# A change to a kernel

A Trainium2 kernel in Tile for eight cores. Each change is traced through the code before it is run; then its result is given, and at the end why.

## The inputs

From the reference program:

~~~python
D_MODEL = 1024
BATCH = 1
SEQ = 1024
DEPTH = 1
A_HEADS = 4
A_HEAD_DIM = 64
A_WIDTH = A_HEADS * A_HEAD_DIM
IDX_HEADS = 4
IDX_DIM = 64
TOPK_MAX = 256
B_GROUPS = 4
B_WIDTH = 256
B_GROUP_DIM = B_WIDTH // B_GROUPS
CHUNK = 128
C_HEADS = 4
C_HEAD_DIM = 32
C_V_DIM = 2 * C_HEAD_DIM
C_WIDTH = C_HEADS * C_V_DIM
N_BRANCH = 3
D_FF = 4 * D_MODEL
Q_BLOCK = 128
EPS = 1e-6
NEG = -1e30
IN_SIZES = (
    A_WIDTH, A_WIDTH, A_WIDTH,
    IDX_HEADS * IDX_DIM, IDX_DIM, IDX_HEADS,
    2 * B_WIDTH,
    C_HEADS * 2 * C_HEAD_DIM,
    C_HEADS * 2 * C_HEAD_DIM,
    C_WIDTH,
    N_BRANCH * D_MODEL,
)
N_IN = sum(IN_SIZES)
kernel_name = "hybrid_dsa_gmlp_diffattn_gated"
_first_inputs = setup_float32
_narrow_inputs = setup_float32
~~~

The reference program's inputs, by name, type and shape, before any split over the cores:

~~~text
x: bfloat16 [1, 1024, 1024]
attn_norm_g: bfloat16 [1, 1024]
w_in: bfloat16 [1, 1024, 5444]
idx_k_norm_g: bfloat16 [1, 64]
idx_k_norm_b: bfloat16 [1, 64]
sgu_norm_g: bfloat16 [1, 256]
sgu_norm_b: bfloat16 [1, 256]
sgu_w_s: bfloat16 [1, 4, 128, 128]
sgu_b_s: bfloat16 [1, 4, 128]
diff_lambda: bfloat16 [1, 4, 32]
diff_subln_g: bfloat16 [1, 64]
w_branch_a: bfloat16 [1, 256, 1024]
w_branch_b: bfloat16 [1, 256, 1024]
w_branch_c: bfloat16 [1, 256, 1024]
w_out: bfloat16 [1, 1024, 1024]
mlp_norm_g: bfloat16 [1, 1024]
w_ff1: bfloat16 [1, 1024, 4096]
w_ff2: bfloat16 [1, 4096, 1024]
final_norm_g: bfloat16 [1024]
~~~

## The kernel

This version passes the check below.

~~~python
import math
import numpy as np
import ml_dtypes
import concourse.bass as bass
import concourse.tile as tile
from concourse import mybir
from concourse.libnrt import PhysicalAddress, get_dma_mask_from_physical, logical_to_physical_core_id
from concourse.masks import make_identity
F32 = mybir.dt.float32
F16 = mybir.dt.float16
BF = mybir.dt.bfloat16
I16 = mybir.dt.int16
AF = mybir.ActivationFunctionType
OP = mybir.AluOpType
AX = mybir.AxisListType
ALL = [list(range(8))]
EPS = 1e-6
NEGV = -(2.0 ** 100)
UT, UK = 2.0 ** 60, 2.0 ** 80
def input_shard_spec():
    return {
        "x": (None, ("core_a", "core_b", "hbm"), None),
        "w_ff1": (None, None, "hbm"),
        "w_ff2": (None, None, "hbm"),
        "final_norm_g": ("hbm",),
    }
def kernel(tc, ins, outs):
    nc = tc.nc
    V, A, G, PE, SY = nc.vector, nc.scalar, nc.gpsimd, nc.tensor, nc.sync
    pos = np.arange(1024)
    cap_t = np.where(pos[None, :] <= pos[:, None], 16256.0, -16256.0)
    cap_d = nc.inline_tensor(cap_t.astype(ml_dtypes.bfloat16), name="cap_tbl")
    p = np.arange(128)
    tri_t = np.concatenate([np.where(p[None, :] <= p[:, None], 0.0, NEGV), np.where(p[None, :] >= p[:, None], 0.0, NEGV)], axis=1)
    tri_d = nc.inline_tensor(tri_t.astype(ml_dtypes.bfloat16), name="tri_tbl")
    from contextlib import ExitStack
    es = ExitStack()
    cp = es.enter_context(tc.tile_pool(name="cp", bufs=1))
    wp = es.enter_context(tc.tile_pool(name="wp", bufs=12))
    sp = es.enter_context(tc.tile_pool(name="sp", bufs=3))
    st = es.enter_context(tc.tile_pool(name="st", bufs=4))
    ps = es.enter_context(tc.psum_pool(name="ps", bufs=2))
    def after(ld, target):
        tc.add_manual_dep(ld.ins, target.ins.name, mybir.DependencyInfo(mybir.DependencyClass.Sync, mybir.DependencyReason.DATA), reason="order of loads")
    w_in = ins["w_in"][0]
    loads = []
    def ld(dst, src):
        i = SY.dma_start(out=dst, in_=src)
        loads.append(i)
        return i
    def throttle(n):
        if len(loads) > n:
            after(loads[-1], loads[-1 - n])
    def wt():
        return wp.tile([128, 8, 512], BF, name="w", tag="w")
    def wcols(t, o, a, b):
        return ld(t[:, :, o:o + b - a], w_in[:, a:b].rearrange("(k p) n -> p k n", p=128))
    xt = cp.tile([128, 1024], BF, name="xt")
    ld(xt[:], ins["x"][0])
    g12 = cp.tile([16, 128], BF, name="g12")
    ld(g12[0:8, :], ins["attn_norm_g"][0].rearrange("(k p) -> k p", p=128))
    ld(g12[8:16, :], ins["mlp_norm_g"][0].rearrange("(k p) -> k p", p=128))
    w_idx = wt()
    wcols(w_idx, 0, 768, 1092)
    w_qk = wt()
    wcols(w_qk, 0, 1604, 2116)
    kgb = cp.tile([128, 2], BF, name="kgb")
    for i in range(2):
        ld(kgb[64 * i:64 * i + 64, 0:1], ins["idx_k_norm_g"].rearrange("a d -> d a"))
        ld(kgb[64 * i:64 * i + 64, 1:2], ins["idx_k_norm_b"].rearrange("a d -> d a"))
    w_cv = wt()
    wcols(w_cv, 0, 2116, 2372)
    pid = SY.partition_id()
    tri = cp.tile([128, 2, 128], BF, name="tri")
    ld(tri[:], tri_d[:].rearrange("p (a b) -> p a b", a=2))
    wsg = cp.tile([128, 4, 128], BF, name="wsg")
    ld(wsg[:], ins["sgu_w_s"][0].rearrange("g t s -> t g s"))
    cap = sp.tile([128, 1024], BF, name="cap", tag="capeqn", bufs=1)
    ika = cp.tile([128, 8, 128], F16, name="ika")
    cr = cp.tile([128, 8, 128], F16, name="cr")
    yr = cp.tile([128, 8, 64], F16, name="yr")
    kva = sp.tile([128, 8, 520], F16, name="kva", tag="kva", bufs=1)
    hTa = [wp.tile([128, 8, 4, 128], F16, name="w", tag="w") for _ in range(2)]
    gs = wp.tile([128, 8, 3, 128], F16, name="w", tag="w")
    gt = cp.tile([128, 8, 384], F16, name="gt")
    gtb = gt[:].rearrange("p r (c t) -> p (r c) t", c=3)
    es.enter_context(tc.manual_schedule(engines={mybir.EngineType.PE, mybir.EngineType.Activation, mybir.EngineType.DVE, mybir.EngineType.Pool, mybir.EngineType.SP}))
    ecc = ExitStack()
    cc = ecc.enter_context(tc.collective(replica_groups=ALL, shared_outs=[ika[:], cr[:], yr[:], kva[:], hTa[0][:], hTa[1][:], gt[:]], sems=7))
    warm = cp.tile([128, 512], BF, name="warm")
    V.memset(warm[:], 0.5)
    kqT = cp.tile([128, 2, 8, 128], F16, name="kqT")
    qT = cp.tile([128, 4, 128], F16, name="qT")
    mpad = cp.tile([128, 8, 34], F16, name="mpad")
    G.memset(mpad[:], 0.0)
    G.memset(gs[:, 0, 0, 0:2], 0.0)
    wa0 = st.tile([128, 1], F32, name="wa0")
    A.activation(wa0[:], warm[:, 0:1], AF.Square)
    mhalf = cp.tile([128, 4], F32, name="mhalf")
    G.memset(mhalf[:], -0.5)
    idb = cp.tile([128, 128], BF, name="idb")
    make_identity(nc, idb[:])
    idf = cp.tile([128, 128], F16, name="idf")
    make_identity(nc, idf[:])
    ones = cp.tile([128, 1024], BF, name="ones")
    vaug = cp.tile([128, 8, 65], F16, name="vaug")
    kvm = cp.tile([128, 520], F16, name="kvm")
    def warmup(n, tag="O"):
        pw = ps.tile([128, 512], F32, name="pw", tag=tag)
        for _ in range(n):
            PE.matmul(pw[:], warm[:, 0:128], warm[:], start=True, stop=True)
    warmup(6)
    def rstd_of(ss, n, mul):
        m = st.tile([128, n], F32, name="rs_m", tag=f"rs_m{n}")
        V.tensor_scalar(m[:], ss, mul, EPS, OP.mult, OP.add)
        r = st.tile([128, n], F32, name="rs_r", tag=f"rs_r{n}")
        G.tensor_tensor(r[:], m[:], mhalf[:, 0:n], OP.pow)
        return r
    def rstd_two(s):
        m = st.tile([128, 1], F32, name="rs_m", tag="rs_m1")
        V.tensor_scalar(m[:], s[:, 0:1], s[:, 1:2], EPS, OP.add, OP.add)
        r = st.tile([128, 1], F32, name="rs_r", tag="rs_r1")
        G.tensor_tensor(r[:], m[:], mhalf[:, 0:1], OP.pow)
        return r
    def transpose4(src, ident, dt):
        t = ps.tile([128, 4, 128], dt, name="tp", tag="T")
        for k in range(4):
            PE.transpose(t[:, k, :], src[:, k * 128:(k + 1) * 128], ident[:])
        return t
    def bcast(ap, shape):
        return ap.to_broadcast(shape)
    j1 = sp.tile([128, 1024], BF, name="j1", tag="junk", bufs=1)
    s1 = st.tile([128, 2], F32, name="s1")
    A.activation(j1[:, 0:512], xt[:, 0:512], AF.Square, scale=1.0 / 32, accum_out=s1[:, 0:1])
    V.scalar_tensor_tensor(j1[:, 512:1024], xt[:, 512:1024], 1.0 / 1024, xt[:, 512:1024], OP.mult, OP.mult, accum_out=s1[:, 1:2])
    r1 = rstd_two(s1)
    tg = ps.tile([128, 16], BF, name="tg", tag="T")
    PE.transpose(tg[:], g12[:], idb[0:16, 0:16])
    gT = cp.tile([128, 16], F32, name="gT")
    A.copy(gT[:], tg[:])
    warmup(3)
    xh = sp.tile([128, 1024], F16, name="xh", tag="junk", bufs=1)
    V.tensor_scalar(xh[:], xt[:], r1[:], None, OP.mult)
    hT = cp.tile([128, 8, 128], F16, name="hT")
    th = [ps.tile([128, 5, 128], F16, name="th", tag="T") for _ in range(2)]
    for k in (5, 6, 7):
        PE.transpose(th[1][:, k - 5, :], xh[:, k * 128:(k + 1) * 128], idf[:])
    for k in range(5):
        PE.transpose(th[0][:, k, :], xh[:, k * 128:(k + 1) * 128], idf[:])
    for k in (5, 6, 7):
        A.activation(hT[:, k, :], th[1][:, k - 5, :], AF.Copy, scale=gT[:, k:k + 1])
    for a, b in ((0, 3), (3, 5)):
        V.tensor_tensor(hT[:, a:b, :], th[0][:, a:b, :], bcast(gT[:, a:b].unsqueeze(2), [128, b - a, 128]), OP.mult)
    pik = ps.tile([128, 512], F32, name="pik", tag="O")
    for k in range(8):
        PE.matmul(pik[:, 0:68], hT[:, k, :], w_idx[:, k, 256:324], start=(k == 0), stop=(k == 7))
    bst = st.tile([128, 6], F32, name="bst")
    V.bn_stats(bst[:], pik[:, 0:64])
    mv = st.tile([128, 2], F32, name="mv")
    V.bn_aggr(mv[:], bst[:])
    rk = rstd_of(mv[:, 1:2], 1, 1.0)
    piq = ps.tile([128, 512], F32, name="piq", tag="O")
    for c in range(2):
        for k in range(8):
            PE.matmul(piq[:, c * 128:c * 128 + 128], w_idx[:, k, c * 128:c * 128 + 128], hT[:, k, :], start=(k == 0), stop=(k == 7))
    qiT = cp.tile([128, 2, 128], F16, name="qiT")
    A.activation(qiT[:].rearrange("p c t -> p (c t)"), piq[:, 0:256], AF.Copy, scale=2.0 ** -6)
    kn = sp.tile([128, 2, 64], F16, name="kn", bufs=1)
    i_kn = V.tensor_scalar(kn[:], bcast(pik[:, 0:64].unsqueeze(1), [128, 2, 64]), mv[:, 0:1], rk[:], OP.subtract, OP.mult)
    tk = ps.tile([128, 128], F16, name="tk", tag="T")
    PE.transpose(tk[:], kn[:].rearrange("p a d -> p (a d)"), idf[:])
    pc = ps.tile([128, 512], F32, name="pc", tag="O")
    for k in range(8):
        PE.matmul(pc[:], hT[:, k, :], w_qk[:, k, :], start=(k == 0), stop=(k == 7))
    ikm = cp.tile([128, 128], F16, name="ikm")
    i_ikm = V.tensor_scalar(ikm[:], tk[:], kgb[:, 0:1], kgb[:, 1:2], OP.mult, OP.add)
    inc = cc.remote_dma_broadcast_einops(ika[:], ikm[:], remote_sem=cc.sems[0], repeat="R p f -> S p R f")
    cc.wait_inc(cc.sems[0], inc, acquire=[ika[:]])
    G.memset(kqT[:], 0.0)
    G.memset(kqT[32:34, 1, :, :], 256.0)
    G.memset(qT[:], 0.0)
    wi = cp.tile([128, 4], F32, name="wi")
    V.tensor_copy(wi[:], pik[:, 64:68])
    wa_ = st.tile([128, 1], F32, name="wa_")
    V.tensor_reduce(wa_[:], wi[:], AX.X, OP.max, apply_absolute_value=True)
    V.tensor_scalar(wa_[:], wa_[:], 1e-30, None, OP.max)
    wr_ = st.tile([128, 1], F32, name="wr_")
    V.reciprocal(wr_[:], wa_[:])
    V.tensor_scalar(wi[:], wi[:], wr_[:], None, OP.mult)
    dw = cp.tile([128, 4, 128], F16, name="dw")
    for h in range(4):
        i_dw = V.tensor_scalar(dw[:, h, :], idf[:], wi[:, h:h + 1], None, OP.mult)
    am2_ = st.tile([128, 2], F32, name="am2_")
    def dots(dst, h, n):
        b0 = 64 * (h % 2)
        PE.matmul(dst, qiT[b0:b0 + 64, h // 2, :], ika[b0:b0 + 64, 4 * n:4 * n + 4, :].rearrange("p r t -> p (r t)"), start=True, stop=True)
    rl = [[sp.tile([128, 2, 512], F16, name="rl", bufs=4) for _ in range(2)] for _ in range(2)]
    def wsum(n):
        psc = ps.tile([128, 512], F32, name="psc", tag="O")
        for h in range(4):
            PE.matmul(psc[:], dw[:, h, :], rl[n][h // 2][:, h % 2, :], start=(h == 0), stop=(h == 3))
        return psc
    pd = [ps.tile([128, 2, 512], F32, name="pd", tag="S") for _ in range(2)]
    for hp in range(2):
        for j in range(2):
            dots(pd[hp][:, j, :], 2 * hp + j, 0)
    pdt = [ps.tile([128, 512], F32, name="pdt", tag="T") for _ in range(2)]
    for j in range(2):
        dots(pdt[j][:], j, 1)
    i_r = A.activation(rl[0][1][:], pd[1][:], AF.Relu)
    A.activation(rl[1][0][:, 0, :], pdt[0][:], AF.Relu)
    pcv = ps.tile([128, 512], F32, name="pcv", tag="O")
    for k in range(8):
        PE.matmul(pcv[:, 0:256], hT[:, k, :], w_cv[:, k, 0:256], start=(k == 0), stop=(k == 7))
    cs = cp.tile([128, 8, 128], F16, name="cs")
    V.tensor_copy(cs[:, :, 0:32], pc[:, 0:256].rearrange("p (m d) -> p m d", m=8))
    V.tensor_copy(cs[:, :, 32:64], pc[:, 256:512].rearrange("p (m d) -> p m d", m=8))
    for c in range(2):
        i_cs = A.copy(cs[:, c:8:2, 64:128], pcv[:, 0:256].rearrange("p (m d) -> p m d", m=4))
    inc = cc.remote_dma_broadcast_einops(cr[:], cs[:], remote_sem=cc.sems[1], rearrange="R P S F -> S P R F")
    cc.wait_inc(cc.sems[1], inc, acquire=[cr[:]])
    w_uv = wt()
    after(ld(w_uv[:, 0:4, :], w_in[0:512, 1092:1604].rearrange("(k p) n -> p k n", p=128)), i_ikm)
    after(ld(cap[:], cap_d[bass.ds(pid * 128, 128), :]), i_ikm)
    uv2 = ld(w_uv[:, 4:8, :], w_in[512:1024, 1092:1604].rearrange("(k p) n -> p k n", p=128))
    after(uv2, i_dw)
    fgr = cp.tile([1, 512], BF, name="fgr")
    ld(fgr[:], ins["final_norm_g"][:].partition_broadcast(1))
    fg = cp.tile([128, 512], BF, name="fg")
    bs4 = cp.tile([4, 128], BF, name="bs4")
    ld(bs4[:], ins["sgu_b_s"][0])
    dl = cp.tile([128, 4, 32], BF, name="dl")
    ld(dl[:], ins["diff_lambda"][0].partition_broadcast(128))
    w_aq = wt()
    aq_ = wcols(w_aq, 0, 0, 512)
    w_av = wt()
    wcols(w_av, 0, 512, 768)
    vgb = cp.tile([128, 2, 256], BF, name="vgb")
    ld(vgb[:, 0, :], ins["sgu_norm_g"][0].partition_broadcast(128))
    ld(vgb[:, 1, :], ins["sgu_norm_b"][0].partition_broadcast(128))
    slg = cp.tile([128, 1], BF, name="slg")
    for i in range(2):
        ld(slg[i * 64:(i + 1) * 64, :], ins["diff_subln_g"].rearrange("a d -> d a"))
    w_gs = wt()
    ld(w_gs[:, :, 0:384], w_in[:, bass.ds(pid * 384 + 2372, 384)].rearrange("(k p) n -> p k n", p=128))
    big = []
    def big_ld(dst, src, ahead=3):
        k = dst.shape[1] // 2
        for i in range(2):
            big.append(ld(dst[:, i * k:i * k + k], src[:, i * k:i * k + k]))
            if len(big) > ahead:
                after(big[-1], big[-1 - ahead])
    def ld_br(nm):
        t = wt()
        v = t[:, 0:4, :].rearrange("p (k n) c -> p k (n c)", k=2)
        big_ld(v, ins[nm][0].rearrange("(k p) n -> p k n", p=128))
        w_br.append(v)
    w_br = []
    ld_br("w_branch_b")
    ld_br("w_branch_c")
    ld_br("w_branch_a")
    w_o = []
    for i in range(2):
        t = wt()
        big_ld(t[:], ins["w_out"][0][:, 512 * i:512 * (i + 1)].rearrange("(k p) n -> p k n", p=128))
        w_o.append(t)
    w1, w2 = [], []
    for i in range(4):
        t = wt()
        big_ld(t[:], ins["w_ff1"][0][:, 512 * i:512 * (i + 1)].rearrange("(k p) n -> p k n", p=128), 2)
        w1.append(t)
    for i in range(4):
        t = wt()
        big_ld(t[:], ins["w_ff2"][0][1024 * i:1024 * (i + 1), :].rearrange("(k p) n -> p k n", p=128), 2)
        w2.append(t)
    V.tensor_scalar(rl[0][0][:], pd[0][:], 0.0, None, OP.max)
    pd3 = ps.tile([128, 2, 512], F32, name="pd", tag="S")
    for j in range(2):
        dots(pd3[:, j, :], 2 + j, 1)
    after(aq_, A.activation(rl[1][0][:, 1, :], pdt[1][:], AF.Relu))
    sc0 = wsum(0)
    V.tensor_scalar(rl[1][1][:], pd3[:], 0.0, None, OP.max)
    V.tensor_reduce(am2_[:, 0:1], sc0[:], AX.X, OP.max, apply_absolute_value=True)
    sc1 = wsum(1)
    V.tensor_reduce(am2_[:, 1:2], sc1[:], AX.X, OP.max, apply_absolute_value=True)
    tq = ps.tile([64, 8, 128], F16, name="tq", tag="T")
    for r in range(8):
        PE.transpose(tq[:, r, :], cr[:, r, 0:64], idf[:])
    warmup(4, "T")
    for a in range(0, 8, 4):
        for c in range(2):
            A.copy(kqT[0:32, c, a:a + 4, :], tq[32 * c:32 * c + 32, a:a + 4, :])
    qcT, kcT = kqT[:, 0, :, :], kqT[:, 1, :, :]
    am = st.tile([128, 1], F32, name="am")
    V.tensor_scalar(am[:], am2_[:, 0:1], am2_[:, 1:2], 1e-30, OP.max, OP.max)
    V.tensor_scalar(am[:], am[:], 1.0 / 16000, None, OP.mult)
    ar = st.tile([128, 1], F32, name="ar")
    V.reciprocal(ar[:], am[:])
    key = cp.tile([128, 1024], I16, name="key")
    for n, sc in ((0, sc0), (1, sc1)):
        V.scalar_tensor_tensor(key[:, 512 * n:512 * n + 512], sc[:], ar[:], cap[:, 512 * n:512 * n + 512], OP.mult, OP.min)
    G.memset(vaug[:, :, 64:65], 1.0)
    G.memset(kvm[:, 256:520], 1.0)
    G.tensor_copy(vaug[:, :, 0:64], cr[:, :, 64:128])
    G.memset(ones[:], 1.0)
    G.tensor_copy(wa0[:], key[:, 0:1])
    for i in range(2):
        inc = cc.remote_dma_broadcast_einops(hTa[i][:].rearrange("p r a b -> p r (a b)"), hT[:, 4 * i:4 * i + 4, :].rearrange("p a b -> p (a b)"), remote_sem=cc.sems[4 + i], repeat="R p f -> S p R f")
        cc.wait_inc(cc.sems[4 + i], inc, acquire=[hTa[i][:]])
    mxc = cp.tile([128, 8], F32, name="mxc")
    Sx = {}
    def c_s(i):
        S = Sx[i] = ps.tile([128, 1024], F32, name="Sc", tag="S")
        for c in range(i // 4 + 1):
            hi = min(4 * c + 4, i + 1)
            diag = hi == i + 1
            PE.matmul(S[:, 512 * c:128 * hi], qcT[:, i, :], kcT[:, 4 * c:hi, :].rearrange("p a b -> p (a b)"), start=True, stop=not diag)
            if diag:
                PE.matmul(S[:, 128 * i:128 * i + 128], idb[:], tri[:, 0, :], start=False, stop=True)
    scs = {}
    def c_half(i):
        w = 128 * (i + 1)
        scs[i] = sp.tile([128, 1024], BF, name="scb", tag="rl", bufs=4)
        A.copy(scs[i][:, 0:w], Sx[i][:, 0:w])
    def c_max(i):
        w = 128 * (i + 1)
        V.tensor_scalar(scs[i][:, 0:w], scs[i][:, 0:w], 1.0, -3.0e38, OP.mult, OP.max, accum_out=mxc[:, i:i + 1])
    uv = sp.tile([128, 512], F32, name="uv", bufs=1)
    wsT = cp.tile([128, 4, 128], BF, name="wsT")
    bs = cp.tile([128, 4], F32, name="bs")
    pu_ = []
    def b0():
        pu_.append(ps.tile([128, 512], F32, name="puv", tag="O"))
        for k in range(4):
            PE.matmul(pu_[0][:], hT[:, k, :], w_uv[:, k, :], start=(k == 0), stop=False)
    def b1():
        puv = pu_[0]
        for k in range(4, 8):
            PE.matmul(puv[:], hT[:, k, :], w_uv[:, k, :], start=False, stop=(k == 7))
        tw = ps.tile([128, 5, 128], BF, name="tw", tag="T")
        for g in range(4):
            PE.transpose(tw[:, g, :], wsg[:, g, :], idb[:])
        PE.transpose(tw[:, 4, 0:4], bs4[:], idb[0:4, 0:4])
        ux = sp.tile([128, 512], F32, name="ux", tag="mg", bufs=2)
        A.copy(ux[:], puv[:])
        G.tensor_tensor(uv[:], ux[:], ux[:], OP.mult)
        G.tensor_scalar(uv[:], uv[:], 0.044715, 1.0, OP.mult, OP.add)
        G.tensor_tensor(uv[:], uv[:], ux[:], OP.mult)
        uvs.append(ux)
        A.copy(wsT[:], tw[:, 0:4, :])
        A.copy(bs[:], tw[:, 4, 0:4])
        G.affine_select(out=wsT[:], in_=wsT[:], compare_op=OP.is_ge, fill=0.0, base=0, pattern=[[0, 4], [1, 128]], channel_multiplier=-1)
    bst2 = st.tile([128, 6], F32, name="bst2")
    mv2 = st.tile([128, 2], F32, name="mv2")
    rv = st.tile([128, 1], F32, name="rv")
    vt = sp.tile([128, 256], F32, name="vt", bufs=1)
    vnb = sp.tile([128, 256], BF, name="vnb", bufs=1)
    yb = sp.tile([128, 256], BF, name="yb", bufs=1)
    def b3():
        G.tensor_scalar(rv[:], mv2[:, 1:2], EPS, None, OP.add)
        G.tensor_tensor(rv[:], rv[:], mhalf[:, 0:1], OP.pow)
        G.tensor_scalar(vt[:], uv[:, 256:512], mv2[:, 0:1], rv[:], OP.subtract, OP.mult)
        G.tensor_tensor(vt[:], vt[:], vgb[:, 0, :], OP.mult)
        G.tensor_tensor(vnb[:], vt[:], vgb[:, 1, :], OP.add)
    def b4():
        psg = ps.tile([128, 512], F32, name="psg", tag="O")
        for g in range(4):
            PE.matmul(psg[:, g * 64:g * 64 + 64], wsT[:, g, :], vnb[:, g * 64:g * 64 + 64], start=(g == 0), stop=(g == 3))
        for g in range(4):
            A.activation(vt[:, g * 64:g * 64 + 64], psg[:, g * 64:g * 64 + 64], AF.Identity, bias=bs[:, g:g + 1])
        G.tensor_tensor(yb[:], vt[:], uv[:, 0:256], OP.mult)
    uvs = []
    def gelu():
        A.activation(uv[:], uv[:], AF.Tanh, scale=math.sqrt(2 / math.pi))
        G.tensor_scalar(uv[:], uv[:], 1.0, 0.5, OP.add, OP.mult)
        G.tensor_tensor(uv[:], uv[:], uvs[0][:], OP.mult)
    def mnc0():
        V.tensor_scalar(mpad[:, :, 32:33], mxc[:].unsqueeze(2), -1.0 / 256, None, OP.mult)
    def mnc1():
        V.scalar_tensor_tensor(mpad[:, :, 33:34], mxc[:].unsqueeze(2), -1.0 / 256, mpad[:, :, 32:33], OP.mult, OP.subtract)
    def c_row():
        for a in range(0, 8, 4):
            tm = ps.tile([128, 4, 128], F32, name="tm", tag="T")
            for i in range(a, a + 4):
                PE.matmul(tm[0:34, i - a, :], mpad[:, i, :], idf[:], start=True, stop=True)
            A.copy(kqT[32:34, 0, a:a + 4, :], tm[32:34, :, :])
    ys = cp.tile([128, 8, 64], F16, name="ys")
    po_ = {}
    def c_st(i):
        S = ps.tile([128, 8, 128], F32, name="ScT", tag="S")
        for j in range(i + 1):
            PE.matmul(S[:, j, :], kqT[:, 1, j, :], kqT[:, 0, i, :], start=True, stop=(j != i))
        PE.matmul(S[:, i, :], idb[:], tri[:, 1, :], start=False, stop=True)
        pT = sp.tile([128, 8, 128], F16, name="pT", bufs=3)
        A.activation(pT[:, 0:i + 1, :], S[:, 0:i + 1, :], AF.Exp, scale=32 ** -0.5)
        return pT
    def c_pv(i, pT):
        if i % 4 == 0:
            po_[i // 4] = ps.tile([128, 4, 65], F32, name="poc", tag="T")
        for j in range(i + 1):
            PE.matmul(po_[i // 4][:, i % 4, :], pT[:, j, :], vaug[:, j, :], start=(j == 0), stop=(j == i))
    def c_norm(g):
        rc4 = st.tile([128, 4, 1], F32, name="rc4")
        V.reciprocal(rc4[:], po_[g][:, :, 64:65])
        V.tensor_tensor(ys[:, 4 * g:4 * g + 4, :], po_[g][:, :, 0:64], bcast(rc4[:], [128, 4, 64]), OP.mult)
    incs = {}
    def c_back():
        incs["y"] = cc.remote_dma_broadcast_einops(yr[:], ys[:], remote_sem=cc.sems[2], rearrange="R P S F -> S P R F")
    def c_back_wait():
        cc.wait_inc(cc.sems[2], incs["y"], acquire=[yr[:]])
    pk_ = []
    def a_k(cs_):
        if not pk_:
            pk_.append(ps.tile([128, 512], F32, name="pk", tag="O"))
        for c in cs_:
            for k in range(8):
                PE.matmul(pk_[0][:, c * 128:c * 128 + 128], w_aq[:, k, c * 128:c * 128 + 128], hT[:, k, :], start=(k == 0), stop=(k == 7))
    def a_v():
        pv = ps.tile([128, 512], F32, name="pv", tag="O")
        for k in range(8):
            PE.matmul(pv[:, 0:256], hT[:, k, :], w_av[:, k, 0:256], start=(k == 0), stop=(k == 7))
        A.copy(kvm[:, 0:256], pk_[0][:, 256:512])
        A.copy(kvm[:, 256:516].rearrange("p (h d) -> p h d", h=4)[:, :, 0:64], pv[:, 0:256].rearrange("p (h d) -> p h d", h=4))
        for b in range(2):
            A.copy(qT[64 * b:64 * b + 64, b:4:2, :], pk_[0][64 * b:64 * b + 64, 0:256].rearrange("p (c t) -> p c t", c=2))
        incs["a"] = cc.remote_dma_broadcast_einops(kva[:], kvm[:], remote_sem=cc.sems[3], repeat="R p f -> S p R f")
    nlam = cp.tile([128, 1], F32, name="nlam")
    slf = cp.tile([128, 1], F32, name="slf")
    le = st.tile([128, 2], F32, name="le")
    ls = st.tile([128, 2], F32, name="ls")
    lt_ = st.tile([128, 2, 32], F32, name="lt_", bufs=1)
    def lam0():
        V.tensor_tensor(lt_[:], dl[:, 0:4:2, :], dl[:, 1:4:2, :], OP.mult)
    def lam1():
        V.tensor_reduce(ls[:], lt_[:], AX.X, OP.add)
    def lam_exp():
        A.activation(le[:], ls[:], AF.Exp)
    def lam2():
        V.tensor_scalar(nlam[:], le[:, 1:2], le[:, 0:1], -0.2, OP.subtract, OP.add)
    yc = cp.tile([128, 4, 64], F32, name="yc")
    ycn = sp.tile([128, 4, 64], F16, name="ycn", bufs=1)
    ysq = sp.tile([128, 4, 64], F32, name="ysq", bufs=1)
    def yc1():
        G.tensor_scalar(slf[:], slg[:], 0.8, None, OP.mult)
        G.tensor_scalar(yc[:], yr[:, 1:8:2, :], nlam[:], None, OP.mult)
        G.tensor_tensor(yc[:], yc[:], yr[:, 0:8:2, :], OP.add)
        G.tensor_tensor(ysq[:], yc[:], yc[:], OP.mult)
    yss = st.tile([128, 4], F32, name="yss")
    def yc2():
        V.tensor_reduce(yss[:], ysq[:], AX.X, OP.add)
    def yc3():
        ry = st.tile([128, 4], F32, name="ry")
        G.tensor_scalar(ry[:], yss[:], 1.0 / 64, EPS, OP.mult, OP.add)
        G.tensor_tensor(ry[:], ry[:], mhalf[:], OP.pow)
        G.tensor_tensor(ycn[:], yc[:], bcast(ry[:].unsqueeze(2), [128, 4, 64]), OP.mult)
    pg_, gth_ = {}, {}
    def gate_mm(u, ks=range(8)):
        j, h = u // 2, 4 * (u % 2)
        if ks[0] == 0:
            pg_[u] = ps.tile([128, 512], F32, name="pg", tag="O")
        for k in ks:
            PE.matmul(pg_[u][:], w_gs[:, k, 128 * j:128 * j + 128], hTa[k // 4][:, h:h + 4, k % 4, :], start=(k == 0), stop=(k == 7))
    def gate_tanh(u):
        gth_[u] = sp.tile([128, 512], F16, name="gth", bufs=3)
        A.activation(gth_[u][:], pg_[u][:], AF.Tanh, scale=0.5)
    def gate_add(u, E=G):
        h = 4 * (u % 2)
        E.tensor_scalar(gs[:, h:h + 4, u // 2, :], gth_[u][:].rearrange("p (s t) -> p s t", s=4), 1.0, None, OP.add)
    def gate(u, ks=range(8)):
        gate_mm(u, ks)
        if ks[-1] == 7:
            gate_tanh(u)
            gate_add(u)
    def gates_back():
        incs["g"] = cc.remote_dma_broadcast_einops(gt[:], gs[:].rearrange("p s c t -> p s (c t)"), remote_sem=cc.sems[6], rearrange="R P S F -> S P R F")
        cc.wait_inc(cc.sems[6], incs["g"], acquire=[gt[:]])
    pbs_, mgs = {}, {}
    yT_ = {}
    def branch_t(j, tag):
        y, dt, idn = ((yb[:], BF, idb), (ycn[:].rearrange("p h d -> p (h d)"), F16, idf))[j]
        ty = ps.tile([128, 2, 128], dt, name="ty", tag=tag)
        for k in range(2):
            PE.transpose(ty[:, k, :], y[:, k * 128:k * 128 + 128], idn[:])
        yT = yT_[j] = sp.tile([128, 2, 128], dt, name=f"yT{j}", bufs=1)
        if j == 1:
            A.activation(yT[:], ty[:], AF.Copy, scale=slf[:])
        else:
            A.copy(yT[:], ty[:])
        pbs_[j] = sp.tile([128, 8, 128], F16, name="pbs", bufs=2)
    def branch_p(j, n, tag, yT):
        pb = ps.tile([128, 4, 128], F32, name="pb", tag=tag)
        for c in range(4):
            q = slice((4 * n + c) * 128, (4 * n + c) * 128 + 128)
            for k in range(2):
                PE.matmul(pb[:, c, :], w_br[j][:, k, q], yT[:, k, :], start=(k == 0), stop=(k == 1))
        return pb
    def branch_m(j, n, tag="O"):
        A.copy(pbs_[j][:, 4 * n:4 * n + 4, :], branch_p(j, n, tag, yT_[j])[:])
    def tmul(j, n, E=G):
        if j not in mgs:
            mgs[j] = sp.tile([128, 8, 128], F16, name="mg", tag="mg", bufs=2)
        a = slice(4 * n, 4 * n + 4)
        E.tensor_tensor(mgs[j][:, a, :], gtb[:, 8 * (j + 1) + 4 * n:8 * (j + 1) + 4 * n + 4, :], pbs_[j][:, a, :], OP.mult)
    def tsum(n, E=G):
        a = slice(4 * n, 4 * n + 4)
        E.tensor_tensor(mgs[0][:, a, :], mgs[0][:, a, :], mgs[1][:, a, :], OP.add)
    cand = cp.tile([128, 1], F32, name="cand")
    V.memset(cand[:], 0.0)
    cmp = sp.tile([128, 1024], BF, name="cmp", tag="junk", bufs=1)
    def bisect(b, f1=None, f2=None):
        cnt = st.tile([128, 1], F32, name="cnt")
        V.tensor_scalar(cmp[:], key[:], cand[:], 0.0, OP.is_ge, OP.add, accum_out=cnt[:])
        if f1 is not None:
            f1()
        d = st.tile([128, 1], F32, name="d")
        if b > 0:
            V.tensor_scalar(d[:], cnt[:], 255.5, 0.5, OP.is_ge, OP.subtract)
        else:
            V.tensor_scalar(d[:], cnt[:], 255.5, 1.0, OP.is_ge, OP.subtract)
        if f2 is not None:
            f2()
        if b > 0:
            V.scalar_tensor_tensor(cand[:], d[:], float(2 ** b), cand[:], OP.mult, OP.add)
        else:
            V.tensor_tensor(cand[:], d[:], cand[:], OP.add)
    pts = {}
    def cstep(i, fill=None):
        pts[i] = c_st(i)
        if fill is not None:
            fill()
        if i > 0:
            c_pv(i - 1, pts[i - 1])
    def cm(i):
        return lambda: c_max(i)
    def seq(*fs):
        def f():
            for g in fs:
                g()
        return f
    lo, hi = range(4), range(4, 8)
    for i in range(2):
        c_s(i)
        c_half(i)
    bisect(14, cm(0), cm(1))
    for i in range(2, 4):
        c_s(i)
        c_half(i)
    b0()
    b1()
    bisect(13, cm(2), cm(3))
    for i in range(4, 6):
        c_s(i)
        c_half(i)
    bisect(12, lam0, lam1)
    lam_exp()
    for i in range(6, 8):
        c_s(i)
        c_half(i)
    bisect(11, cm(4), cm(5))
    gelu()
    a_k((2, 3))
    a_k((0, 1))
    bisect(10, cm(6), cm(7))
    pfg = ps.tile([128, 512], F32, name="pfg", tag="T")
    PE.matmul(pfg[:], ones[0:1, 0:128], fgr[:], start=True, stop=True)
    a_v()
    bisect(9, mnc0, mnc1)
    c_row()
    A.copy(fg[:], pfg[:])
    bisect(8, lambda: V.bn_stats(bst2[:], uv[:, 256:512]), lambda: V.bn_aggr(mv2[:], bst2[:]))
    b3()
    bisect(7, lam2, None)
    cstep(0, lambda: gate(0, lo))
    cstep(1)
    cstep(2, lambda: gate(1, lo))
    cstep(3, lambda: gate(0, hi))
    bisect(6)
    cstep(4, lambda: gate(1, hi))
    b4()
    bisect(5)
    cstep(5)
    bisect(4)
    cstep(6, lambda: gate(2, lo))
    bisect(3)
    cstep(7)
    c_pv(7, pts[7])
    branch_t(0, "O")
    gate_mm(2, hi)
    bisect(2)
    bisect(1)
    bisect(0)
    cc.wait_inc(cc.sems[3], incs["a"], acquire=[kva[:]])
    V.tensor_scalar(cand[:], cand[:], -16100.0, None, OP.max)
    nbias = st.tile([128, 1], F32, name="nbias")
    V.tensor_scalar(nbias[:], cand[:], -1.0, -0.5, OP.mult, OP.add)
    eqn = sp.tile([128, 1024], BF, name="eqn", tag="capeqn", bufs=1)
    V.tensor_scalar(eqn[:], key[:], cand[:], -UT, OP.is_equal, OP.mult)
    c_norm(0)
    cbig = st.tile([128, 1], F32, name="cbig")
    V.tensor_scalar(cbig[:], cand[:], -UK, None, OP.mult)
    sg = st.tile([128, 1], F32, name="sg")
    sgj = sp.tile([128, 1024], BF, name="sgj", tag="junk", bufs=1)
    A.activation(sgj[:], key[:], AF.Sign, bias=nbias[:], accum_out=sg[:])
    kd = sp.tile([128, 1024], BF, name="kd", tag="mg", bufs=2)
    A.activation(kd[:], key[:], AF.Identity, bias=cbig[:], scale=UK)
    cum = sp.tile([128, 1024], F32, name="cum", tag="sm", bufs=3)
    V.tensor_tensor_scan(cum[:], ones[:], eqn[:], 0.0, OP.mult, OP.add)
    needn = st.tile([128, 1], F32, name="needn")
    V.tensor_scalar(needn[:], sg[:], 0.5 * UT, 255.5 * UT, OP.mult, OP.add)
    c_norm(1)
    c_back()
    c_back_wait()
    ex = sp.tile([128, 1024], BF, name="ex", tag="mg", bufs=2)
    V.scalar_tensor_tensor(ex[:], cum[:], needn[:], kd[:], OP.subtract, OP.add)
    V.tensor_scalar(ex[:], ex[:], 0.0, None, OP.min)
    def a_s(h):
        ch = h // 2
        S = ps.tile([128, 1024], F32, name="Sa", tag="S")
        for n in range(2):
            PE.matmul(S[:, n * 512:n * 512 + 512], qT[:, h, :], kva[:, 4 * n:4 * n + 4, ch * 128:ch * 128 + 128], start=True, stop=True)
        return S
    gate_tanh(2)
    gate_mm(3)
    Ss = [a_s(0), a_s(1)]
    gate_tanh(3)
    gate_mm(4)
    yc1()
    gate_add(2)
    gate_add(3)
    sms = {}
    def a_max(h):
        sm = sms[h] = sp.tile([128, 1024], F32, name="sm", tag="sm", bufs=3)
        mn = sms[h, 0] = st.tile([128, 1], F32, name="mn")
        V.tensor_tensor_reduce(sm[:], Ss[h][:], ex[:], -0.125, 3.0e38, OP.add, OP.min, mn[:])
    def a_exp(h):
        pa = sp.tile([128, 1024], F16, name="pa", tag="rl", bufs=4)
        A.activation(pa[:], sms[h][:], AF.Exp, bias=sms[h, 0][:], scale=-1.0)
        pas.append(pa)
    def a_t(pa, engs):
        pT = sp.tile([128, 8, 128], F16, name="pT", bufs=3)
        for i in range(2):
            t = transpose4(pa[:, 512 * i:512 * i + 512], idf, F16)
            if engs[i] is A:
                A.copy(pT[:, 4 * i:4 * i + 4, :], t[:])
            else:
                V.tensor_copy(pT[:, 4 * i:4 * i + 4, :], t[:])
        return pT
    def a_pv(h, pT):
        for j in range(8):
            PE.matmul(oa[:, h, :], pT[:, j, :], kva[:, j, 256 + 65 * h:256 + 65 * h + 65], start=(j == 0), stop=(j == 7))
    pas = []
    a_max(0)
    yc2()
    yc3()
    a_exp(0)
    gate_tanh(4)
    gate_mm(5, lo)
    Ss.append(a_s(2))
    a_max(1)
    a_exp(1)
    gate_mm(5, hi)
    Ss.append(a_s(3))
    a_max(2)
    gate_add(4, V)
    gate_tanh(5)
    a_exp(2)
    oa = ps.tile([128, 4, 65], F32, name="oa", tag="O")
    pT0 = a_t(pas[0], (V, V))
    gate_add(5, V)
    gates_back()
    ecc.close()
    a_max(3)
    pb0_ = [branch_p(0, 0, "S", yT_[0]), branch_p(0, 1, "O", yT_[0])]
    pT1 = a_t(pas[1], (A, V))
    a_exp(3)
    a_pv(0, pT0)
    branch_t(1, "S")
    for n in range(2):
        A.copy(pbs_[0][:, 4 * n:4 * n + 4, :], pb0_[n][:])
    pT2 = a_t(pas[2], (V, V))
    a_pv(1, pT1)
    pT3 = a_t(pas[3], (V, V))
    branch_m(1, 0)
    branch_m(1, 1, "S")
    a_pv(2, pT2)
    a_pv(3, pT3)
    warmup(3, "T")
    tmul(0, 1)
    tmul(1, 1)
    tsum(1)
    tmul(0, 0, V)
    ra = st.tile([128, 4, 1], F32, name="ra")
    V.reciprocal(ra[:], oa[:, :, 64:65])
    ya = sp.tile([128, 4, 64], F16, name="ya", bufs=1)
    V.tensor_tensor(ya[:], oa[:, :, 0:64], bcast(ra[:], [128, 4, 64]), OP.mult)
    tmul(1, 0, V)
    ty = ps.tile([128, 2, 128], F16, name="ty", tag="T")
    for k in range(2):
        PE.transpose(ty[:, k, :], ya[:].rearrange("p h d -> p (h d)")[:, k * 128:k * 128 + 128], idf[:])
    warmup(1)
    yaT = sp.tile([128, 2, 128], F16, name="yaT", bufs=1)
    V.tensor_copy(yaT[:], ty[:])
    mT = sp.tile([128, 8, 128], BF, name="mT", tag="rl", bufs=4)
    mga = sp.tile([128, 8, 128], F16, name="mga", tag="rl", bufs=4)
    tsum(0, V)
    pbs2 = [branch_p(2, n, "T", yaT) for n in range(2)]
    for n in range(2):
        a = slice(4 * n, 4 * n + 4)
        V.tensor_tensor(mga[:, a, :], gtb[:, a, :], pbs2[n][:], OP.mult)
        V.tensor_tensor(mT[:, a, :], mga[:, a, :], mgs[0][:, a, :], OP.add)
    x1b = sp.tile([128, 1024], BF, name="x1b", tag="junk", bufs=1)
    h2T = sp.tile([128, 8, 128], BF, name="h2T", tag="rl", bufs=4)
    po = [ps.tile([128, 512], F32, name="po", tag="O") for _ in range(2)]
    def w_out(n, ks):
        for k in ks:
            PE.matmul(po[n][:], mT[:, k, :], w_o[n][:, k, :], start=(k == 0), stop=(k == 7))
    def x1_of(n):
        sl = slice(n * 512, n * 512 + 512)
        V.scalar_tensor_tensor(x1b[:, sl], po[n][:], 0.5, xt[:, sl], OP.mult, OP.add)
    def h2_of(n):
        t = [ps.tile([128, 2, 128], BF, name="tp", tag="T") for _ in range(2)]
        for k in (2, 3, 0, 1):
            PE.transpose(t[k // 2][:, k % 2, :], x1b[:, (4 * n + k) * 128:(4 * n + k + 1) * 128], idb[:])
        for k in range(2, 4):
            A.activation(h2T[:, 4 * n + k, :], t[1][:, k - 2, :], AF.Copy, scale=gT[:, 8 + 4 * n + k:9 + 4 * n + k])
        V.tensor_tensor(h2T[:, 4 * n:4 * n + 2, :], t[0][:], bcast(gT[:, 8 + 4 * n:10 + 4 * n].unsqueeze(2), [128, 2, 128]), OP.mult)
    aTg = [wt() for _ in range(2)]
    aTv = [t[:].rearrange("p (a b) c -> p a (b c)", a=2) for t in aTg]
    h2g = sp.tile([128, 8, 128], BF, name="h2g", tag="rl", bufs=4)
    xg = sp.tile([128, 2, 513], F32, name="xg", tag="sm", bufs=3)
    ecc = ExitStack()
    cc = ecc.enter_context(tc.collective(replica_groups=ALL, shared_outs=[t[:] for t in aTg] + [h2g[:], xg[:]], sems=6))
    def arms():
        for arm in tc.SwitchCoreId([mybir.EngineType.Pool], n=256):
            lg = arm.logical
            yield lg % 8, [int(logical_to_physical_core_id(lg - lg % 8 + r, arm.node_id_4, trn_type="TRN2")) for r in range(8)]
    def send(phys, me, moves, sem):
        m = 0xFFFF
        for to, _, _ in moves:
            m &= get_dma_mask_from_physical(phys[me], phys[to])
        pieces = []
        for to, dst, src in moves:
            pa = PhysicalAddress.from_phys(phys[to])
            pieces.append(([src], [bass.Dst(dst, rid=pa.rid, pnc=pa.pnc, write_sem=sem.sem)]))
        cc.remote_dma_fused([bass.RemoteDMATransfer(dma_engine_mask=m, pieces=pieces)])
    pf_ = {}
    def ff1(u, f, ks):
        if (u, f) not in pf_:
            pf_[u, f] = ps.tile([128, 4, 128], F32, name="pf", tag="S")
        pf = pf_[u, f]
        for k in ks:
            for j in range(4):
                rhs = h2g[:, k, :] if u else h2T[:, k, :]
                PE.matmul(pf[:, j, :], w1[f][:, k, j * 128:j * 128 + 128], rhs, start=(k == 0 and j == 0), stop=(k == 7 and j == 3))
    w_out(0, lo)
    w_out(0, hi)
    x1_of(0)
    w_out(1, lo)
    h2_of(0)
    w_out(1, hi)
    x1_of(1)
    ff1(0, 0, lo)
    h2_of(1)
    ff1(0, 1, lo)
    for me, phys in arms():
        for n in range(2):
            a = slice(4 * n, 4 * n + 4)
            send(phys, me, [(me ^ 1, h2g[:, a, :], h2T[:, a, :])], cc.sems[n])
    for n in range(2):
        cc.wait_inc(cc.sems[n], 16, acquire=[h2g[:, 4 * n:4 * n + 4, :]])
    ff1(0, 0, hi)
    ff1(0, 1, hi)
    aT = sp.tile([128, 2, 4, 520], BF, name="aT", tag="kva", bufs=1)
    s2 = st.tile([128, 2], F32, name="s2")
    rq = st.tile([128, 1], F32, name="rq")
    x1 = sp.tile([128, 2, 513], F32, name="x1", tag="sm", bufs=3)
    def norm2():
        j2 = sp.tile([128, 1024], BF, name="j2", tag="mg", bufs=2)
        for n in range(2):
            sl = slice(n * 512, n * 512 + 512)
            V.scalar_tensor_tensor(x1[:, n, 0:512], po[n][:], 0.5, xt[:, sl], OP.mult, OP.add)
            A.activation(j2[:, sl], x1[:, n, 0:512], AF.Square, scale=1.0 / 32, accum_out=s2[:, n:n + 1])
        ss2 = st.tile([128, 1], F32, name="ss2")
        V.tensor_scalar(ss2[:], s2[:, 0:1], s2[:, 1:2], EPS, OP.add, OP.add)
        V.reciprocal(rq[:], ss2[:])
        V.tensor_copy(x1[:, :, 512:513], bcast(rq[:].unsqueeze(2), [128, 2, 1]))
    for u in range(2):
        for f in range(4):
            if u or f > 1:
                ff1(u, f, range(8))
            rr = sp.tile([128, 4, 128], BF, name="rr", bufs=2)
            A.activation(rr[:], pf_[u, f][:], AF.Relu)
            V.tensor_tensor(aT[:, u, f, 0:512].rearrange("p (a b) -> p a b", a=4), rr[:], rr[:], OP.mult)
            if u == 0 and f == 1:
                norm2()
    wa1 = st.tile([128, 1], F32, name="wa1")
    A.activation(wa1[:], warm[:, 0:1], AF.Sqrt)
    for me, phys in arms():
        b, c = me - me % 2, me % 2
        for u in range(2):
            p = (c + u) % 2
            for f in range(4):
                send(phys, me, [(b + d, aTv[c][:, p, f * 512:f * 512 + 512], aT[:, u, f, 0:512]) for d in range(2)], cc.sems[5 if p else 3 + c])
            if u == 0:
                send(phys, me, [(b + d, xg[:, c, :], x1[:, d, :]) for d in range(2)], cc.sems[2])
    cc.wait_inc(cc.sems[2], 32, acquire=[xg[:]])
    for c in range(2):
        cc.wait_inc(cc.sems[3 + c], 64, acquire=[aTv[c][:, 0, :]])
    cc.wait_inc(cc.sems[5], 128, acquire=[aTv[c][:, 1, :] for c in range(2)])
    ecc.close()
    x2 = sp.tile([128, 2, 513], F32, name="x2", tag="sm", bufs=3)
    s3 = cp.tile([128, 2, 4], F32, name="s3")
    j3 = sp.tile([128, 512], BF, name="j3", tag="junk", bufs=1)
    ob = sp.tile([128, 2, 512], BF, name="ob", tag="mg", bufs=2)
    s8 = cp.tile([128, 2, 4, 2, 4], F32, name="s8")
    epsc = cp.tile([128, 1], F32, name="epsc")
    ogs = [wt(), wt()]
    G.memset(epsc[:], EPS)
    G.memset(s3[:], 0.0)
    G.memset(s8[:], 0.0)
    for o in ogs:
        G.memset(o[:].bitcast(F32), 0.0)
    ov = [o[:].rearrange("p (r h) c -> p r (h c)", r=4) for o in ogs]
    out_r = outs[0][0].rearrange("(r p) f -> p r f", p=128)
    ecc = ExitStack()
    cc = ecc.enter_context(tc.collective(replica_groups=ALL, shared_outs=[o[:] for o in ogs] + [s8[:]], sems=4, alternate_barrier_sems=True))
    cuts = (((0, 256), (256, 512)), ((0, 256), (256, 384), (384, 448), (448, 512)))
    def rows(p):
        pieces, pys = cuts[p], {}
        def mm(i, ks):
            a, b = pieces[i]
            if i not in pys:
                pys[i] = ps.tile([128, 512], F32, name="py", tag="O")
            for c in ks:
                for q in range(16):
                    PE.matmul(pys[i][:, 0:b - a], aTv[c][:, p, q * 128:q * 128 + 128], w2[2 * c + q // 8][:, q % 8, a:b], start=(c == 0 and q == 0), stop=(c == 1 and q == 15))
        if p == 0:
            mm(0, (0,))
            mm(1, (0,))
        for i, (a, b) in enumerate(pieces):
            mm(i, (0, 1) if p else (1,))
            py = pys[i]
            V.scalar_tensor_tensor(x2[:, p, a:b], py[:, 0:b - a], xg[:, p, 512:513], xg[:, p, a:b], OP.mult, OP.add)
            A.activation(j3[:, a:b], x2[:, p, a:b], AF.Square, scale=1.0 / 32, accum_out=s3[:, p, i:i + 1])
            V.tensor_tensor(ob[:, p, a:b], x2[:, p, a:b], fg[:, a:b], OP.mult)
        for me, phys in arms():
            g, c = me // 2, me % 2
            for a, b in pieces:
                send(phys, me, [(0, ov[p][:, g, 512 * c + a:512 * c + b], ob[:, p, a:b])], cc.sems[p])
            send(phys, me, [(0, s8[:, p, g, c, :], s3[:, p, :])], cc.sems[2 + p])
            if me == 0:
                inc = sum(bin(get_dma_mask_from_physical(k, phys[0])).count("1") for k in phys)
                cc.wait_inc(cc.sems[2 + p], inc, acquire=[s8[:, p]])
                cc.wait_inc(cc.sems[p], len(pieces) * inc, acquire=[ov[p]])
    def store(p):
        sr = st.tile([128, 4], F32, name="sr")
        V.tensor_reduce(sr[:], s8[:, p].rearrange("p g c i -> p g (c i)"), axis=AX.X, op=OP.add)
        m3 = st.tile([128, 4], F32, name="m3")
        A.activation(m3[:], sr[:], AF.Sqrt, bias=epsc[:])
        r3 = st.tile([128, 4], F32, name="r3")
        V.reciprocal(r3[:], m3[:])
        for g in range(4):
            if g == 2:
                A.activation(ov[p][:, g, :], ov[p][:, g, :], AF.Copy, scale=r3[:, g:g + 1])
            else:
                V.tensor_scalar(ov[p][:, g, :], ov[p][:, g, :], r3[:, g:g + 1], None, OP.mult)
            SY.dma_start(out=out_r[:, 2 * g + p, :], in_=ov[p][:, g, :])
    rows(0)
    store(0)
    rows(1)
    store(1)
    ecc.close()
    es.close()
~~~

## The check

Each version is built for the chip and then run in the instruction-level simulator with its race detector on. The run must end, and the outputs must be finite and agree with the reference within bounds. A version can fail by a data race, a semaphore race, a deadlock, NaN or inf, wrong values, a read of memory that it has not written, or a refusal by the build. The simulator fills memory that was never written with NaN and refuses most reads of bytes that still belong to an earlier tile. Tile gives a tile its slot at its first write; tiles of one tag take their slots in the order in which the code first writes them, while other ready work may be reordered; a deadlock over slots is found when the kernel is built.

## Change 1, to the kernel above

~~~diff
--- before.py
+++ after.py
@@ -219,11 +219,9 @@
         i_cs = A.copy(cs[:, c:8:2, 64:128], pcv[:, 0:256].rearrange("p (m d) -> p m d", m=4))
     inc = cc.remote_dma_broadcast_einops(cr[:], cs[:], remote_sem=cc.sems[1], rearrange="R P S F -> S P R F")
     cc.wait_inc(cc.sems[1], inc, acquire=[cr[:]])
-    w_uv = wt()
-    after(ld(w_uv[:, 0:4, :], w_in[0:512, 1092:1604].rearrange("(k p) n -> p k n", p=128)), i_ikm)
     after(ld(cap[:], cap_d[bass.ds(pid * 128, 128), :]), i_ikm)
-    uv2 = ld(w_uv[:, 4:8, :], w_in[512:1024, 1092:1604].rearrange("(k p) n -> p k n", p=128))
-    after(uv2, i_dw)
+    w_gs = wt()
+    after(ld(w_gs[:, :, 0:384], w_in[:, bass.ds(pid * 384 + 2372, 384)].rearrange("(k p) n -> p k n", p=128)), i_ikm)
     fgr = cp.tile([1, 512], BF, name="fgr")
     ld(fgr[:], ins["final_norm_g"][:].partition_broadcast(1))
     fg = cp.tile([128, 512], BF, name="fg")
@@ -241,8 +239,8 @@
     slg = cp.tile([128, 1], BF, name="slg")
     for i in range(2):
         ld(slg[i * 64:(i + 1) * 64, :], ins["diff_subln_g"].rearrange("a d -> d a"))
-    w_gs = wt()
-    ld(w_gs[:, :, 0:384], w_in[:, bass.ds(pid * 384 + 2372, 384)].rearrange("(k p) n -> p k n", p=128))
+    w_uv = wt()
+    uv_ = [ld(w_uv[:, 4 * i:4 * i + 4, :], w_in[512 * i:512 * (i + 1), 1092:1604].rearrange("(k p) n -> p k n", p=128)) for i in range(2)]
     big = []
     def big_ld(dst, src, ahead=3):
         k = dst.shape[1] // 2
@@ -277,7 +275,7 @@
     pd3 = ps.tile([128, 2, 512], F32, name="pd", tag="S")
     for j in range(2):
         dots(pd3[:, j, :], 2 + j, 1)
-    after(aq_, A.activation(rl[1][0][:, 1, :], pdt[1][:], AF.Relu))
+    A.activation(rl[1][0][:, 1, :], pdt[1][:], AF.Relu)
     sc0 = wsum(0)
     V.tensor_scalar(rl[1][1][:], pd3[:], 0.0, None, OP.max)
     V.tensor_reduce(am2_[:, 0:1], sc0[:], AX.X, OP.max, apply_absolute_value=True)
@@ -289,7 +287,9 @@
     warmup(4, "T")
     for a in range(0, 8, 4):
         for c in range(2):
-            A.copy(kqT[0:32, c, a:a + 4, :], tq[32 * c:32 * c + 32, a:a + 4, :])
+            i_kq = A.copy(kqT[0:32, c, a:a + 4, :], tq[32 * c:32 * c + 32, a:a + 4, :])
+            if not a and not c:
+                after(aq_, i_kq)
     qcT, kcT = kqT[:, 0, :, :], kqT[:, 1, :, :]
     am = st.tile([128, 1], F32, name="am")
     V.tensor_scalar(am[:], am2_[:, 0:1], am2_[:, 1:2], 1e-30, OP.max, OP.max)
@@ -299,14 +299,13 @@
     key = cp.tile([128, 1024], I16, name="key")
     for n, sc in ((0, sc0), (1, sc1)):
         V.scalar_tensor_tensor(key[:, 512 * n:512 * n + 512], sc[:], ar[:], cap[:, 512 * n:512 * n + 512], OP.mult, OP.min)
+    for i in range(2):
+        inc = cc.remote_dma_broadcast_einops(hTa[i][:].rearrange("p r a b -> p r (a b)"), hT[:, 4 * i:4 * i + 4, :].rearrange("p a b -> p (a b)"), remote_sem=cc.sems[4 + i], repeat="R p f -> S p R f")
+        cc.wait_inc(cc.sems[4 + i], inc, acquire=[hTa[i][:]])
     G.memset(vaug[:, :, 64:65], 1.0)
     G.memset(kvm[:, 256:520], 1.0)
     G.tensor_copy(vaug[:, :, 0:64], cr[:, :, 64:128])
     G.memset(ones[:], 1.0)
-    G.tensor_copy(wa0[:], key[:, 0:1])
-    for i in range(2):
-        inc = cc.remote_dma_broadcast_einops(hTa[i][:].rearrange("p r a b -> p r (a b)"), hT[:, 4 * i:4 * i + 4, :].rearrange("p a b -> p (a b)"), remote_sem=cc.sems[4 + i], repeat="R p f -> S p R f")
-        cc.wait_inc(cc.sems[4 + i], inc, acquire=[hTa[i][:]])
     mxc = cp.tile([128, 8], F32, name="mxc")
     Sx = {}
     def c_s(i):
@@ -538,6 +537,7 @@
                 g()
         return f
     lo, hi = range(4), range(4, 8)
+    lo, hi = range(4), range(4, 8)
     for i in range(2):
         c_s(i)
         c_half(i)
@@ -545,47 +545,47 @@
     for i in range(2, 4):
         c_s(i)
         c_half(i)
-    b0()
-    b1()
+    gate_mm(0, lo)
+    gate_mm(1, lo)
     bisect(13, cm(2), cm(3))
     for i in range(4, 6):
         c_s(i)
         c_half(i)
+    gate_mm(0, hi)
     bisect(12, lam0, lam1)
     lam_exp()
     for i in range(6, 8):
         c_s(i)
         c_half(i)
+    gate_tanh(0)
+    gate_add(0)
+    gate_mm(1, hi)
+    gate_tanh(1)
+    gate_add(1)
     bisect(11, cm(4), cm(5))
-    gelu()
-    a_k((2, 3))
-    a_k((0, 1))
     bisect(10, cm(6), cm(7))
     pfg = ps.tile([128, 512], F32, name="pfg", tag="T")
     PE.matmul(pfg[:], ones[0:1, 0:128], fgr[:], start=True, stop=True)
-    a_v()
+    A.copy(fg[:], pfg[:])
+    gate_mm(2, lo)
     bisect(9, mnc0, mnc1)
     c_row()
-    A.copy(fg[:], pfg[:])
-    bisect(8, lambda: V.bn_stats(bst2[:], uv[:, 256:512]), lambda: V.bn_aggr(mv2[:], bst2[:]))
-    b3()
+    bisect(8)
     bisect(7, lam2, None)
-    cstep(0, lambda: gate(0, lo))
-    cstep(1)
-    cstep(2, lambda: gate(1, lo))
-    cstep(3, lambda: gate(0, hi))
+    cstep(0, lambda: a_k((2, 3)))
+    cstep(1, lambda: a_k((0, 1)))
+    cstep(2, a_v)
     bisect(6)
-    cstep(4, lambda: gate(1, hi))
-    b4()
+    cstep(3, lambda: gate(2, hi))
     bisect(5)
-    cstep(5)
+    cstep(4, b0)
     bisect(4)
-    cstep(6, lambda: gate(2, lo))
+    cstep(5, b1)
     bisect(3)
+    cstep(6, lambda: gate(3, lo))
     cstep(7)
     c_pv(7, pts[7])
-    branch_t(0, "O")
-    gate_mm(2, hi)
+    gate(3, hi)
     bisect(2)
     bisect(1)
     bisect(0)
@@ -595,7 +595,6 @@
     V.tensor_scalar(nbias[:], cand[:], -1.0, -0.5, OP.mult, OP.add)
     eqn = sp.tile([128, 1024], BF, name="eqn", tag="capeqn", bufs=1)
     V.tensor_scalar(eqn[:], key[:], cand[:], -UT, OP.is_equal, OP.mult)
-    c_norm(0)
     cbig = st.tile([128, 1], F32, name="cbig")
     V.tensor_scalar(cbig[:], cand[:], -UK, None, OP.mult)
     sg = st.tile([128, 1], F32, name="sg")
@@ -603,6 +602,8 @@
     A.activation(sgj[:], key[:], AF.Sign, bias=nbias[:], accum_out=sg[:])
     kd = sp.tile([128, 1024], BF, name="kd", tag="mg", bufs=2)
     A.activation(kd[:], key[:], AF.Identity, bias=cbig[:], scale=UK)
+    gelu()
+    c_norm(0)
     cum = sp.tile([128, 1024], F32, name="cum", tag="sm", bufs=3)
     V.tensor_tensor_scan(cum[:], ones[:], eqn[:], 0.0, OP.mult, OP.add)
     needn = st.tile([128, 1], F32, name="needn")
@@ -619,14 +620,9 @@
         for n in range(2):
             PE.matmul(S[:, n * 512:n * 512 + 512], qT[:, h, :], kva[:, 4 * n:4 * n + 4, ch * 128:ch * 128 + 128], start=True, stop=True)
         return S
-    gate_tanh(2)
-    gate_mm(3)
     Ss = [a_s(0), a_s(1)]
-    gate_tanh(3)
     gate_mm(4)
     yc1()
-    gate_add(2)
-    gate_add(3)
     sms = {}
     def a_max(h):
         sm = sms[h] = sp.tile([128, 1024], F32, name="sm", tag="sm", bufs=3)
@@ -650,24 +646,28 @@
             PE.matmul(oa[:, h, :], pT[:, j, :], kva[:, j, 256 + 65 * h:256 + 65 * h + 65], start=(j == 0), stop=(j == 7))
     pas = []
     a_max(0)
+    gate_tanh(4)
+    gate_add(4, V)
+    gate_mm(5)
+    a_exp(0)
+    gate_tanh(5)
+    V.bn_stats(bst2[:], uv[:, 256:512])
+    V.bn_aggr(mv2[:], bst2[:])
+    Ss.append(a_s(2))
+    a_max(1)
+    gate_add(5, V)
+    gates_back()
+    b3()
     yc2()
     yc3()
-    a_exp(0)
-    gate_tanh(4)
-    gate_mm(5, lo)
-    Ss.append(a_s(2))
-    a_max(1)
     a_exp(1)
-    gate_mm(5, hi)
     Ss.append(a_s(3))
     a_max(2)
-    gate_add(4, V)
-    gate_tanh(5)
     a_exp(2)
+    b4()
+    branch_t(0, "T")
     oa = ps.tile([128, 4, 65], F32, name="oa", tag="O")
     pT0 = a_t(pas[0], (V, V))
-    gate_add(5, V)
-    gates_back()
     ecc.close()
     a_max(3)
     pb0_ = [branch_p(0, 0, "S", yT_[0]), branch_p(0, 1, "O", yT_[0])]
~~~

### Trace

1. The hunks, in order.
 - Loads: `w_uv` (two halves) moves after `slg`; `w_gs` moves up, behind `i_ikm`. Tag `w`, pool `wp`, 12 slots, SP queue.
 - `aq_` now waits for the first `A.copy` into `kqT` instead of a Relu.
 - The `hTa` broadcasts (`sems[4]`, `sems[5]`) move ahead of the Pool memsets; `G.tensor_copy(wa0[:], key[:, 0:1])` goes.
 - `lo, hi` is written twice.
 - The bisect section: gates 0 and 1 early, `gate_mm(2, lo)` after `fg`, then `a_k`, `a_v`, `gate(2, hi)`, `b0`, `b1`, gate 3 inside the `cstep` calls. PSUM tags `O`, `T`, `S`.
 - `c_norm(0)` and `gelu()` move after `kd`.
 - Gates 2 and 3 leave the attention head; gates 4 and 5, `bn_stats`, `gates_back`, `b3`, `b4`, `branch_t(0, "T")` are reordered there.

2. Loads. Could the SP queue stall on a slot of `w`? The tiles before the branch weights are `w_idx`, `w_qk`, `w_cv`, two `hTa`, `gs`, and the four of `w_gs`, `w_aq`, `w_av`, `w_uv`: ten. `w_br` b and c make twelve. `w_br` a and the two `w_o` tiles can follow once `w_idx`, `w_qk`, `w_cv` are done with, and their last uses (`piq`, `pc`, `pcv`) come early. No load needed before `w_uv` stands behind one of the big loads. `after(aq_, i_kq)` makes `w_aq` wait for a copy of `tq`, which needs only `cr` and `idf`; `cap` is loaded ahead of it. No cycle here. The branch loads that follow are in slots or wait on early work.

3. Pool move. Does an `hTa` broadcast now read `hT` early? `hT` is complete before `pik`, and the tile dependency holds that. The removed `wa0` copy wrote a scratch whose value nothing reads afterwards; it only delayed Pool. `vaug`, `kvm` and `ones` are still written before `c_pv(0)`, `a_v` and `pfg`. The duplicate `lo, hi` line alters nothing.

4. PSUM space. `ps` has `bufs=2`. Tag `S` is at most [128, 2, 512] or [128, 1024] fp32, so 4 KiB or two banks a slot, four banks in all; `T` takes two and `O` takes two. The Trainium skill's PSUM page gives 8 banks of 2 KiB per partition, so nothing spare exists: `O` holds exactly two live tiles.

5. Walk of tag `O` from the change on.
 - `sc0`, `sc1` are released after the two `key` instructions.
 - `gate_mm(0, lo)` and `gate_mm(1, lo)`: `pg_[0]`, `pg_[1]` take both slots, left open.
 - `gate_mm(0, hi)` then `gate_tanh(0)` release `pg_[0]`; `gate_mm(1, hi)` then `gate_tanh(1)` release `pg_[1]`. No third `O` tile lies between. `pfg` and `tm` are on `T`.
 - `gate_mm(2, lo)`: `ks[0] == 0`, so `pg_[2]` is created, and k = 0..3 are written. One slot held. It stays open until `gate(2, hi)`, which is the fill of `cstep(3)`.
 - `cstep(0, lambda: a_k((2, 3)))`: `pk_` is empty, so `pk` takes the second slot. Both slots held.
 - `cstep(1, lambda: a_k((0, 1)))`: writes the same `pk`.
 - `cstep(2, a_v)`: `pv = ps.tile([128, 512], F32, name="pv", tag="O")`, then its first matmul. A third tile of `O`.

6. Can either of the two slots be freed before `pv`'s first write? 
 - `pg_[2]` is released after `gate_tanh(2)`. That needs `gate_mm(2, hi)`, which stands in `cstep(3)` on PE, after `pv`'s matmuls and after `bisect(6)`.
 - `pk` is released after its last readers. In `a_v` they are `A.copy(kvm[:, 0:256], pk_[0][:, 256:512])` and the two `A.copy(qT[...], pk_[0][...])`. Between them on ACT stands `A.copy(kvm[:, 256:516]..., pv[:, 0:256]...)`, which reads `pv`.

7. May the work be reordered to escape? The `qT` copies depend only on `pk`, so a free scheduler could put them ahead of the `pv` copy, or put `gate_mm(2, hi)` ahead of `pv`. But the kernel enters `tc.manual_schedule(engines={... PE, ... Activation, DVE, Pool, SP})`, and all these lines lie inside it until `es.close()`. The name and the engine set say that these queues keep the written order. Then the cycle is: `pv` matmul waits for a slot; the `pk` slot waits for the `qT` copies; those stand behind the `pv` copy on ACT; that copy waits for the `pv` matmul. The other slot waits for `gate_mm(2, hi)`, behind the same `pv` matmul on PE. Both ways are closed.

8. Did the earlier order have the same shape? There `gelu()`, `a_k`, `a_k`, `a_v` came when only the finished `puv` had used `O`; its reader `A.copy(ux[:], puv[:])` was already issued. At `a_v` the two slots were `pk` and a free one, and `gate(0, lo)` came later. So `a_v` was never run with a half-filled gate held. The difference is exactly the early `gate_mm(2, lo)`.

9. Remaining places. Tag `T`: `poc` 0 stays live to the later `c_norm(0)`; `tw` in `b1` takes the other slot, its copies to `wsT` and `bs` are in `b1`, and `poc` 1 is first written in the `c_pv(4)` after it. That closes. Tag `mg`: `ux` and `kd` hold both slots, and `gelu()` uses `uvs[0]` before `ex` is written, so `ex` gets the slot of `ux`. That closes as well.

10. Attention head. `pg_[4]` and `pg_[5]` are emptied by their tanh before `psg` and `oa` need `O`. `bn_stats` follows `gelu()`, `b3` follows `bn_aggr`, and `b4` and `branch_t(0, "T")` come before `branch_p(0, ...)` reads `yT_[0]`. All six `gate_add` parts of `gs` precede `gates_back()`. No fault here.

11. Weighing. The only fault found is the third `O` tile at `cstep(2, a_v)`, with `pg_[2]` half accumulated and `pk` unread. It does not depend on timing, and a slot deadlock is found when the kernel is built, before any value is computed. The remaining doubt is whether manual order is kept so strictly on PE and ACT. The forecast is a deadlock over the two slots of tag `O`.

Verdict before the run: it deadlocks (chance of passing: 4 in 100).

### Result

The version deadlocked.

~~~text
concourse.bass_interp.DeadlockException: Deadlock detected!
Tile pv_644 (needed by I-645, InstMatmult from kernel.py::420) is waiting for a slot of tag 'O' of pool 'ps' (bufs=2); all of that tag's slots are held by pg_556, pk_596.
Tile w_353 (needed by I-354, InstDMACopy from kernel.py::48) is waiting for a slot of tag 'w' (without tag= or offset=, a tile's tag is its name) of pool 'wp' (bufs=12); all of that tag's slots are held by w_136, w_137, w_138, w_313, w_324, w_332, w_335, w_338, w_341, w_344, w_347, w_350.
If the tiles on a line above must be live at the same time, raise bufs= for their tag or give some of them another tag.
Core 0, ins I-355, InstDMACopy from kernel.py::48 deadlocked waiting for instruction I-354, InstDMACopy from kernel.py::48 to start in instruction I-355
Core 0, ins I-357, InstDMACopy from kernel.py::48 deadlocked waiting for instruction I-354, InstDMACopy from kernel.py::48 to complete in instruction I-357
Core 0, ins I-361, InstDMACopy from kernel.py::48 deadlocked waiting for instruction I-357, InstDMACopy from kernels/tile_own_584c2168
~~~

## Trying a fix

Steps 5 to 7 found this fault. `pg_556` is the half-filled `pg_[2]`, `pk_596` is `pk`, and `pv_644` is the third tile of tag `O`. A repair has to leave `a_v` one slot, so gate 2 must not be open around it.

~~~diff
--- before.py
+++ after.py
@@ -568,5 +568,4 @@
     PE.matmul(pfg[:], ones[0:1, 0:128], fgr[:], start=True, stop=True)
     A.copy(fg[:], pfg[:])
-    gate_mm(2, lo)
     bisect(9, mnc0, mnc1)
     c_row()
@@ -577,5 +576,5 @@
     cstep(2, a_v)
     bisect(6)
-    cstep(3, lambda: gate(2, hi))
+    cstep(3, lambda: gate(2))
     bisect(5)
     cstep(4, b0)
~~~

At `cstep(2, a_v)` only `pk` is live, so `pv` gets the other slot. The copies in `a_v` empty both before gate 2 opens one in `cstep(3)`, and its tanh frees it. `puv` and gate 3 follow singly. The wait of `w_353` should clear, because `a_k`, `a_v` and `b1` now finish with their weights. Tags `T`, `S` and `mg` stay within their slots. The remaining risk is an ordering fault that the deadlock hid. Chance of passing: 88 in 100.

The patched version passed the check.

The pass confirms that joining gate 2 in `cstep(3)` removes the cycle, though not on a chip. It cures the fault, giving up the early filler `gate_mm(2, lo)`. The cause's "must not be open around it" is too strong: setting the two `qT` copies before the `pv` copy would also free `pk`, untested. The forecast's "empty both before gate 2 opens one" is false: one freed slot is enough. Its reason for `w_353` wrongly counts `a_k` among what now finishes. Counted back through the numbers of the message, `w_324` is `w_av` and `w_332` is `w_uv`, and `w_aq` is not among the holders, so `a_k` had already finished in the failing version.

## Why change 1 failed

The rule is Tile's: a tile gets its slot at its first write, and with both slots of `O` live that write waits for a holder's last reader. Under `tc.manual_schedule` neither that reader nor a write that it needs may stand behind the new tile's own instructions in a queue. Before the change `gate(0, lo)` was written after `a_v`, so no gate was open around `pv`. The stalled weight load is likely `w1[1]`, and it follows from the stall.

On a chip. The build stops while the instructions are being ordered, so no program exists and nothing reaches a chip.

The trace in hindsight. Steps 5 to 7 decided it: the walk of tag `O` finds both ways out closed.

Three steps are false in a detail. Step 1 puts gate 3 inside the `cstep` calls; only `gate(3, lo)` is there, and `gate(3, hi)` stands after `c_pv(7, pts[7])`. Step 2 says of the copy of `tq` that it "needs only `cr` and `idf`". The copy writes `kqT`, so it also waits for `G.memset(kqT[:], 0.0)`, and `tq` needs a slot of tag `T`. Step 7 says that the `qT` copies "depend only on `pk`"; they write `qT`, so they also wait for `G.memset(qT[:], 0.0)`, which stands far earlier. No cycle follows from any of these.

Recounted: ten `w` tiles before the branch weights, eight banks, and two slots of `O` all hold.

Step 7 read strict order from the name `manual_schedule`, a guess about the builder; the deadlock shows that no escape was found. The closings of steps 9 and 10 were not reached in the failing version. The patched version keeps those lines as they are and reached the end with right values.

To carry over. When accumulations are split and moved around others of the same PSUM tag under a manual order, list the open tiles at each first write, and, where they hold all of that tag's slots, check that some holder's remaining writes and reads can all run without the new tile, neither needing it nor standing in a queue behind an instruction that does. They may come later in the code.
